# A change to a kernel

A Trainium2 kernel in raw Bass. Each change is traced through the code before it is run; then its result is given, and at the end why.

## The inputs

From the reference program:

~~~python
D_MODEL = 1024
BATCH = 1
SEQ = 256
DEPTH = 1
DEC_BATCH = 8
DEC_SEQ = 1
PAST_LEN = 1024
PAGE_SIZE = 128
HEAD_DIM = 64
NSA_HEADS = 8
NSA_GROUPS = 2
NSA_HPG = NSA_HEADS // NSA_GROUPS
CMP_BLK = 32
CMP_STRIDE = 16
SEL_BLK = 64
N_SEL = 16
WINDOW = 512
MOBA_HEADS = 8
MOBA_BLK = 256
MOBA_TOPK = 3
N_BUCKETS = 32
MAX_DISTANCE = 1024
PEER_HEADS = 8
PEER_N_KEYS = 128
PEER_HALF = 128
PEER_TOPK = 16
N_EXPERTS = PEER_N_KEYS * PEER_N_KEYS
NSA_QB = 64
MOBA_QB = 16
PEER_BLK = 256
DN_ALPHA = (2 * DEPTH) ** 0.25
DN_BETA = (8 * DEPTH) ** -0.25
LN_EPS = 1e-5
NEG = -1e30
SPLIT_SIZES = (NSA_HEADS * HEAD_DIM, 4 * NSA_GROUPS * HEAD_DIM, 2 * NSA_GROUPS * HEAD_DIM,
               3 * NSA_HEADS, MOBA_HEADS * HEAD_DIM, 2 * MOBA_HEADS * HEAD_DIM, 2 * D_MODEL)
N_IN = sum(SPLIT_SIZES)
kernel_name = 'hybrid_nsa_moba_peer_step'
_drawn_inputs = setup_inputs
def setup_inputs(seed: int = 0) -> dict:
    key = jax.random.key(seed)
    ks = jax.random.split(key, 24)
    f32 = jnp.float32
    n_pages = PAST_LEN // PAGE_SIZE
    n_pool = (DEC_BATCH * n_pages * 5) // 4
    win_len = min(WINDOW, PAST_LEN)
    def nrm(k, shape, scale):
        return jax.random.normal(k, shape, f32) * scale
    page_table = jax.random.permutation(ks[5], n_pool)[:DEC_BATCH * n_pages].reshape(DEC_BATCH, n_pages).astype(jnp.int32)
    return {
        'x_prompt': nrm(ks[0], (BATCH, SEQ, D_MODEL), 1.0),
        'x_sample': nrm(ks[1], (DEC_BATCH, DEC_SEQ, D_MODEL), 1.0),
        'cache_nsa': nrm(ks[2], (DEPTH, n_pool, PAGE_SIZE, 4, NSA_GROUPS, HEAD_DIM), 1.0),
        'cache_moba': nrm(ks[3], (DEPTH, n_pool, PAGE_SIZE, 2, MOBA_HEADS, HEAD_DIM), 1.0),
        'state_nsa_win': nrm(ks[4], (DEPTH, DEC_BATCH, win_len, 2, NSA_GROUPS, HEAD_DIM), 1.0),
        'page_table': page_table,
        'w_in': nrm(ks[6], (DEPTH, D_MODEL, N_IN), D_MODEL ** -0.5),
        'nsa_cmp_pe': nrm(ks[7], (DEPTH, 2, CMP_BLK, HEAD_DIM), 0.02),
        'nsa_cmp_w': nrm(ks[8], (DEPTH, 2, CMP_BLK, HEAD_DIM, HEAD_DIM), (CMP_BLK * HEAD_DIM) ** -0.5),
        'w_branch_a': nrm(ks[9], (DEPTH, NSA_HEADS * HEAD_DIM, D_MODEL), (NSA_HEADS * HEAD_DIM) ** -0.5),
        'w_branch_b': nrm(ks[10], (DEPTH, MOBA_HEADS * HEAD_DIM, D_MODEL), (MOBA_HEADS * HEAD_DIM) ** -0.5),
        'w_out': nrm(ks[11], (DEPTH, D_MODEL, D_MODEL), DN_BETA * D_MODEL ** -0.5),
        'ln1_g': 1.0 + nrm(ks[12], (DEPTH, D_MODEL), 0.02),
        'ln1_b': nrm(ks[13], (DEPTH, D_MODEL), 0.02),
        'peer_wq': nrm(ks[14], (DEPTH, D_MODEL, PEER_HEADS * 2 * PEER_HALF), D_MODEL ** -0.5),
        'peer_keys': nrm(ks[15], (DEPTH, PEER_HEADS, 2, PEER_N_KEYS, PEER_HALF), PEER_HALF ** -0.5),
        'peer_u': nrm(ks[16], (DEPTH, N_EXPERTS, D_MODEL), D_MODEL ** -0.5),
        'peer_v': nrm(ks[17], (DEPTH, N_EXPERTS, D_MODEL), DN_BETA),
        'ln2_g': 1.0 + nrm(ks[18], (DEPTH, D_MODEL), 0.02),
        'ln2_b': nrm(ks[19], (DEPTH, D_MODEL), 0.02),
        'rel_bias': nrm(ks[20], (N_BUCKETS, NSA_HEADS + MOBA_HEADS), 0.5),
    }
def setup_inputs(seed=0):
    import zlib
    import numpy as np
    out = dict(_drawn_inputs(seed))
    spreads = {}
    factors = {'nsa_cmp_pe': 3.829, 'ln2_g': 2.91, 'ln2_b': 2.842}
    for name, (base, spread) in spreads.items():
        noise = np.random.default_rng([zlib.crc32(name.encode()), seed]).standard_normal(out[name].shape)
        drawn = base * np.exp(spread * noise) if base else spread * noise
        out[name] = jnp.asarray(drawn.astype(out[name].dtype))
    for name, factor in factors.items():
        out[name] = (out[name] * factor).astype(out[name].dtype)
    return out
~~~

## The kernel

This version passes the check below. Parts that the changes do not touch are left out, as marked.

~~~python
import math
from contextlib import ExitStack
import concourse.bass as bass
from concourse import mybir
F32 = mybir.dt.float32
U32 = mybir.dt.uint32
I32 = mybir.dt.int32
ALU = mybir.AluOpType
ACT = mybir.ActivationFunctionType
AXX = mybir.AxisListType.X
P = 128
D = 1024
KD = D // P
TP = 256
NB = 8
T = TP + NB
HD = 64
NPAIR = 4
PAST = 1024
# ... lines 20 to 22 left out
NCMP_D = PAST // 16 - 1
# ... lines 24 to 27 left out
ROWS = NB * 8
TOPK = 16
NH = 8
T_QA, T_QB, T_KC, T_VC, T_KS, T_VS, T_KW, T_VW, T_KB, T_VB, T_GATE, T_MRG = 0, 4, 8, 9, 10, 11, 12, 13, 14, 18, 22, 23
# ... lines 32 to 34 left out
W_CONV = T_MRG
W_MRG = W_CONV + 2
W_BRANCH = W_MRG + 16
# ... lines 38 to 41 left out
PGRING = 3
PGW = 640
STRIP = 32
# ... lines 45 to 55 left out
C_ID = 0
C_ONE = C_ID + P
C_MASKC = C_ONE + P
C_HM = C_MASKC + 2
C_GSUM = C_HM + 8
C_SELB = C_GSUM + ROWS
# ... lines 62 to 69 left out
C_B24 = C_M24 + 8
C_KRED = C_B24 + 3
C_HMM = C_KRED + 8
C_SELM = C_HMM + 8
NCONST = C_SELM + 8
def ring_slots():
    slots, before, loads, last, count = [], [], [], {}, {}
# ... lines 77 to 87 left out
        last[slot] = n
# ... lines 89 to 98 left out
class Chain:
    def __init__(self, eng, sem):
        self.eng, self.sem, self.base, self.off = eng, sem, 0, 0
# ... lines 102 to 105 left out
    def loose(self, ins):
        self.off += 1
        ins.then_inc(self.sem, 1)
    def settle(self):
        self.eng.wait_ge(self.sem, self.base + self.off)
# ... lines 111 to 116 left out
def hybrid_layer(nc, a):
    ctx = ExitStack()
    with ctx:
        def sb(name, shape, dt=F32):
            return ctx.enter_context(nc.sbuf_tensor(name, shape, dt))
        def sem(name):
            return ctx.enter_context(nc.semaphore(name))
        cst = sb("cst", [P, NCONST])
# ... lines 125 to 131 left out
        ps = ctx.enter_context(nc.psum_tensor("ps", [P, 8, 512], F32))
# ... lines 133 to 136 left out
        small = sb("small", [P, 128])
        ident = cst[:, C_ID:C_ID + P]
        feat = feat_r[:, :].rearrange("p (n t) -> p n t", t=T)
# ... lines 140 to 151 left out
        biasd = big[:, 5376:7426].rearrange("p (m k) -> p m k", m=2)
        win_v = big[:, 8192:12288].rearrange("p (b c d) -> p b c d", b=NB, c=4)
        win_k = big[:, 12288:16384].rearrange("p (b k) -> p b k", b=NB)
        w_out = [big[:, at:at + 4 * D].rearrange("p (n k) -> p n k", n=4) for at in (12288, 8192)]
        pm = big[:, 0:1025]
# ... lines 157 to 159 left out
        pc = big[0:ROWS, 2563:2626]
# ... lines 161 to 163 left out
        pTc = big[0:NCMP_D, 3906:3970]
# ... lines 165 to 168 left out
        kc_dk = sb("kc_dk", [P, NB * NCMP_D])
# ... lines 170 to 172 left out
        vc_dn = x_flat[0:NCMP_D, NKV * P:NKV * P + NB * P].rearrange("p (b c) -> p b c", b=NB)
        o_part = big[:, 7426:7682]
        new_m, own_m, own_n = big[0:NB, 5376:5888], big[0:NB, 5888:6400], big[0:4 * NB, 6400:6528]
        imp, seg, blk = big[0:ROWS, 7682:7745], big[0:ROWS, 7745:7801], big[0:ROWS, 7801:7849]
# ... lines 177 to 181 left out
        vc_dT = xT_r[:, 0:NB * NCMP_D]
        kcx = feat_r[:, T_MRG * T:T_MRG * T + 576].rearrange("p (c g k) -> p c g k", c=2, g=2)
        other = x_flat[:, NKV * P:NKV * P + 2 * NB * NCMP_D].rearrange("p (c b n) -> p c b n", c=2, b=NB)
        other_p = x_flat[:, 2816:2850].rearrange("p (c n) -> p c n", c=2)
        qbd_m = xT_r[:, 0:NB * P].rearrange("p (b j r) -> p b j r", b=NB, j=NPAIR)
        qa_r = sb("qa_r", [P, NB * ROWS])
        qbd_a = qa_r[:, :].rearrange("p (b r) -> p b r", b=NB)
        ez = sb("ez", [P, 2 * ROWS + P])
        gz = sb("gz", [24, ROWS])
# ... lines 191 to 235 left out
        proj_sb, gates_sb = sem("proj_sb"), sem("gates_sb")
# ... lines 237 to 242 left out
        oT_mm, oT_v = sem("oT_mm"), sem("oT_v")
# ... lines 244 to 248 left out
        strips_zero = sem("strips_zero")
        qbd_sb, ez_sb, sd_mm = (sem(n) for n in ("qbd_sb", "ez_sb", "sd_mm"))
        dmax_sb, dexp_sb, imp_rd, imp_mm, pd_sb, pdt_mm, pdt_sb, pnew_mm, pnz_sb = (
            sem(n) for n in ("dmax_sb", "dexp_sb", "imp_rd", "imp_mm", "pd_sb", "pdt_mm", "pdt_sb", "pnew_mm", "pnz_sb"))
# ... lines 253 to 259 left out
        idx_st, idx_go = sem("idx_st"), sem("idx_go")
        uv_in = [sem(f"uv_in{i}") for i in range(SLOTS)]
        dot_sb, v_used, gel_sb = sem("dot_sb"), sem("v_used"), sem("gel_sb")
        ss_out, ss_in = sem("ss_out"), sem("ss_in")
        diag_sb, nm_sb, y_sb, dve_go = sem("diag_sb"), sem("nm_sb"), sem("y_sb"), sem("dve_go")
# ... lines 265 to 272 stand in the diff
        out_w, out_kv, out_y = sem("out_w"), sem("out_kv"), sem("out_y")
        dve_own, pool_own, act_own = sem("dve_own"), sem("pool_own"), sem("act_own")
        block = ctx.enter_context(nc.Block())
        def kind_of(s):
# ... lines 277 to 295 left out
        def _(sp):
            sp.dma_start(xT_r[:, :], a["xT"]).then_inc(xT_in, 16)
            def weight(n):
                if W_BEFORE[n] is not None:
                    sp.wait_ge(w_used, W_BEFORE[n] + 1)
                sp.dma_start(ring[:, W_SLOT[n], :], a["wall"][n]).then_inc(w_in[W_SLOT[n]], 16)
            for n in range(RING):
                weight(n)
            sp.dma_start(cst[:, :], a["consts"]).then_inc(cst_in, 16)
            turns = W_MRG // RING
# ... lines 306 to 310 left out
            for n in range(turns * RING, W_MRG):
                weight(n)
# ... lines 313 to 321 left out
            for half in range(2):
                if half == 0:
                    load_chunk(0, 0, 0, 0, None)
                    sp.dma_start(a["win_sample"][:, 0:511, :], a["win_state"][:, 1:512, :]).then_inc(out_w, 16)
                    sp.wait_ge(w_used, W_MRG)
                    load_chunk(0, 1, 0, 1, None)
                    for n in range(W_MRG, W_MRG + PGRING):
                        weight(n)
                with sp.Fori(1 - half, NB // 2) as i:
                    for r in range(2):
                        load_chunk(0, i * 2 + r, 4 * half, r, i + NB // 2 * half)
            sp.wait_ge(s_sb_, 4 * NPAIR - 1)
# ... lines 334 to 351 stand in the diff
            sp.wait_ge(out_kv, 16 * 9)
            sp.dma_start(x_n[:, 0:2, :], a["x_prompt"].rearrange("(t p) d -> p t d", p=P)).then_inc(x_in, 16)
            sp.dma_start(x_n[0:NB, 2, :], a["x_sample"]).then_inc(x_in, 16)
            sp.dma_start(lnT[:, :, :], a["ln1_T"]).then_inc(lnT_in, 16)
            for c in range(2):
                sp.dma_start(keysT[c], a["keysT"][:, 8 * c:8 * c + 8, :]).then_inc(keys_in, 16)
            for n in range(W_Q, W_Q + 2):
                weight(n)
            for i, nm in enumerate(("ln1_g", "ln1_b", "ln2_g", "ln2_b")):
                sp.dma_start(ln_rows[:, i, :], a[nm].broadcast_to([P, D])).then_inc(ln_in, 16)
            for n in range(W_Q + 2, NW):
                weight(n)
# ... lines 364 to 376 left out
            with nc.allow_non_contiguous_dma(reason="a small re-layout"):
# ... lines 378 to 390 left out
        def _(pool):
# ... lines 392 to 395 left out
            with pool.Fori(0, NB * NPG - 2 * (T_MRG // 2)) as g:
                load_segment(pool, g, ct_in)
            pool.dma_start(bias_p, a["bias_p"].rearrange("p (h k) -> p h k", h=16)).then_inc(bias_in, 16)
            pool.wait_ge(w_used, W_MRG)
            pool.memset(qz[:, :, :, :], 0.0).then_inc(qz_zero, 1)
            pool.dma_start(biasd, a["bias_d"].rearrange("p (m k) -> p m k", m=2)).then_inc(biasd_in, 16)
            pool.dma_start(win_k, a["win_kT"].rearrange("b p k -> p b k")).then_inc(winpg_in, 16)
            pool.dma_start(win_v, a["win_vr"].rearrange("b p c -> p b c")).then_inc(winpg_in, 16)
            pool.wait_ge(qz_zero, 1)
            def stage_q(j, first):
                for m, tile in ((0, T_QA), (1, T_QB)):
                    done = (qza_sb, qzb_sb)[m]
                    if not first:
                        pool.wait_ge(qk_mm, j * 4 + (m - 1))
                    for r in range(2):
                        pool.tensor_copy(qz[r * HD:(r + 1) * HD, m:m + 1, r, :],
                                         feat[r * HD:(r + 1) * HD, bass.ds(j + tile, 1), 0:TP]).then_inc(done, 1)
            pool.wait_ge(proj_sb, T_MRG + 2)
# ... lines 414 to 420 left out
            for r in range(2):
                rows = slice(r * HD, (r + 1) * HD)
                for j in range(NPAIR):
                    st = j * STRIP + r
                    own(pool.tensor_scalar(qm[rows, st:st + (P + 2) * 7 + 1:P + 2], feat[rows, T_QB + j, TP:T], SCALE, None, ALU.mult))
                    st = j + 4 * r
                    own(pool.tensor_scalar(qa_r[rows, st:st + 72 * 7 + 1:72], feat[rows, T_QA + j, TP:T], SCALE, None, ALU.mult))
            own.settle()
            pool.engine_nop().then_inc(qbd_sb, 1)
# ... lines 430 to 460 left out
        def _(act):
            act.sem_inc(proj_sb, 2)
            act.wait_ge(pt_in, 16)
            with act.Fori(0, T_MRG // 2) as i:
                for j in range(2):
                    load_segment(act, i * 2 + (NB * NPG - 2 * (T_MRG // 2) + j), cta_in)
                    act.wait_ge(w_used, i * 2 + (j + 1))
                    nc.scalar.copy(feat[:, bass.ds(i * 2 + j, 1), :], ps[:, j:j + 1, 0:T]).then_inc(proj_sb, 1)
            act.wait_ge(w_used, T_MRG)
            nc.scalar.copy(feat[:, T_GATE, :], ps[:, 0, 0:T]).then_inc(proj_sb, 1)
            act.wait_ge(proj_sb, T_MRG + 2)
            for c in range(2):
                for g in range(2):
                    for r in range(2):
                        nc.scalar.copy(kcx[r * HD:(r + 1) * HD, c, g, 0:TP // 2],
                                       feat[g * HD:(g + 1) * HD, T_KC + c, r:TP:2]).then_inc(kcx_sb, 1)
            nc.scalar.activation(feat[:, T_GATE, :], feat[:, T_GATE, :], ACT.Sigmoid).then_inc(gates_sb, 1)
# ... lines 478 to 494 left out
            for c in range(2):
                act.wait_ge(w_used, W_CONV + c + 1)
                for g in range(2):
# ... lines 498 to 500 left out
                    nc.scalar.copy(other[dst, c, :, :], ps[src, 4 + 2 * c + g, :].rearrange("p (b n) -> p b n", b=NB)[:, :, lo:lo + NCMP_D]
                                   ).then_inc(csh_sb, 1)
            def exps(u, s):
                act.wait_ge(mx_sb, u + 1)
                w = NCMP_P if s == 0 else None
                for t in range(2):
                    for r in range(2):
# ... lines 508 to 513 left out
                        nc.scalar.activation(v, v, ACT.Exp, bias=small[:, 8 * (s % 2) + i:8 * (s % 2) + i + 1],
                                             accum_out=small[:, 8 * (s % 2) + 4 + i:8 * (s % 2) + 5 + i]).then_inc(exp_sb, 1)
# ... lines 516 to 524 left out
                        exps(j * 4 + (s + 1), (s + 1) % 4)
            exps(0, 0)
            with act.Fori(0, NPAIR - 1) as j:
                body(j, False)
            body(NPAIR - 1, True)
# ... lines 530 to 536 stand in the diff
            done = 0
            for i, v in enumerate((pc, pm, psl, pw)):
                for _ in range(EXP_AFTER[i]):
                    merge_copy(done)
                    done += 1
                act.wait_ge(dmax_sb, i + 1)
# ... lines 543 to 555 stand in the diff
                r = P if tt < 2 else NB
                act.wait_ge(var_sb, n + 3)
                nc.scalar.sqrt(stats[0:r, 15:16], stats[0:r, 14:15]).then_inc(std_sb, 1)
            def features(tt):
                act.wait_ge(hT_mm, tt + 1)
# ... lines 561 to 573 left out
            def first_scores(n):
                act.wait_ge(sc0_mm, n + 1)
                at = rest[:, n, :] if n < 2 else scores[:, n * P:(n + 1) * P]
                nc.scalar.copy(at, ps[:, 2 + n % 2, 0:P]).then_inc(sc0_sb, 1)
# ... lines 578 to 600 left out
            def weights(g, q, weight_of, sample=False):
# ... lines 602 to 608 left out
                own.settle()
                for s in range(UNROLL):
                    out, src = (diag[:, q, s, 0:NB], cst[:, C_KRED:C_KRED + NB]) if sample else (diag[:, q, s, :], ident)
# ... lines 612 to 667 left out
        def _(pe):
            mm, tp = nc.tensor.matmul, nc.tensor.transpose
            pe.wait_ge(xT_in, 16)
            def proj_body(it, tiles):
                for j in range(tiles):
                    pe.wait_ge(w_in[j], it * 16 + 16)
                    pe.wait_ge(proj_sb, it * RING + (j + 1))
# ... lines 675 to 681 left out
            pe.wait_ge(proj_sb, T_MRG + 2)
# ... lines 683 to 698 left out
            pe.wait_ge(ct_in, 16 * (NB * NPG - 2 * (T_MRG // 2)))
            pe.wait_ge(cta_in, 16 * 2 * (T_MRG // 2))
            pe.wait_ge(kcx_sb, 8)
            pe.wait_ge(pe_in, 16)
            for c in range(2):
# ... lines 704 to 707 left out
                for i in range(8):
                    w = ring[:, W_SLOT[n], i * P:(i + 1) * P]
                    for g in range(2):
                        mm(ps[:, 4 + 2 * c + g, :].rearrange("p (a n) -> p a n", n=8), w, ct[:, :, c, g, i, :], start=(i == 0), stop=(i == 7))
                    last = mm(ps[:, 1 + c, 0:36].rearrange("p (g n) -> p g n", g=2), w,
# ... lines 713 to 718 left out
            for b in range(NB):
                last = tp(ps[0:NCMP_D, 2 + b // 4, (b % 4) * P:(b % 4 + 1) * P], vc_dT[:, b * NCMP_D:(b + 1) * NCMP_D], ident)
            last.then_inc(vct_mm, 1)
            def keys(s, j):
                if s == 0:
                    return kc_p[:, 0, 0:NCMP_P]
                return feat[:, {1: T_KS, 2: T_KW, 3: T_KB + j}[s], 0:TP]
            def scores(u, j, s):
# ... lines 727 to 734 left out
                for r in range(2):
                    q = qz[:, 1 if s == 3 else 0, r, :]
                    if s == 0:
                        for t in range(2):
                            i = t * 2 + r
                            last = mm(ps[:, bank, i * NCMP_P:(i + 1) * NCMP_P], q[:, t * P:(t + 1) * P], k, start=True, stop=True)
                    else:
                        mm(ps[:, bank, r * TP:(r + 1) * TP], q[:, P:TP], k, start=True, stop=True)
                        last = mm(ps[:, bank + 1, r * P:(r + 1) * P], q[:, 0:P], k[:, 0:P], start=True, stop=True)
# ... lines 744 to 758 left out
            def values(u, j, s):
# ... lines 760 to 764 left out
                for r in range(2):
                    hs = slice(r * HD, (r + 1) * HD)
                    if s == 0:
                        for t in range(2):
                            last = mm(out[:, (t * 2 + r) * HD:(t * 2 + r + 1) * HD], pT[0:NCMP_P, r * 256 + t * P:r * 256 + (t + 1) * P],
# ... lines 770 to 773 left out
                    mm(o1, pT[:, r * 384:r * 384 + P], v(0), start=True, stop=False)
                    mm(o1, pT[:, r * 384 + P:r * 384 + 2 * P], v(1), start=False, stop=True)
                    last = mm(out[:, r * HD:(r + 1) * HD], pT[:, r * 384 + 2 * P:r * 384 + 3 * P], v(0), start=True, stop=True)
                last.then_inc(pv_mm, 1)
            def decode_scores(c):
                half, b = divmod(c, NB)
                if c == 0:
                    pe.wait_ge(qbd_sb, 1)
                if c == NB:
                    pe.wait_ge(kev_sb, 1)
                pe.wait_ge(kv_in[c % 2], 64 * (c // 2 + 1))
                f, l = b == 0, b == NB - 1
                chunk = pages[:, (c % 2) * 4:(c % 2) * 4 + 4, :]
                for j in range(NPAIR):
                    strip = slice(j * STRIP, (j + 1) * STRIP)
                    mm(ps[strip, (5, 7)[half], :], qbd_m[:, b, j, :], chunk[:, :, j * P:(j + 1) * P], start=f, stop=l, tile_position=(0, j * STRIP))
                at = b // 4 * STRIP
                mm(ps[at:at + STRIP, (6, 5)[half], :], qbd_a[:, b, at:at + STRIP], chunk[:, :, 512:640], start=b % 4 == 0, stop=b % 4 == 3,
                   tile_position=(0, at)).then_inc(kv_used[c % 2], 1)
            scores(0, 0, 0)
            pe.wait_ge(vct_sb, 1)
            for u in range(4 * NPAIR):
                if u + 1 < 4 * NPAIR:
                    scores(u + 1, (u + 1) // 4, (u + 1) % 4)
                rows_to_columns(u, u % 4)
# ... lines 799 to 805 stand in the diff
                for i in range(4):
# ... lines 807 to 824 stand in the diff
                if i == 0:
                    pe.wait_ge(xT_in, 32)
                if i >= 2:
                    pe.wait_ge(proj_sb, T_MRG + 2 + (i - 1))
# ... lines 829 to 840 stand in the diff
                tp(ps[:, 2, g * ROWS:(g + 1) * ROWS], psl[:, g * P:(g + 1) * P], cst[0:ROWS, 0:ROWS])
# ... lines 842 to 853 stand in the diff
                mm(ps[0:NB, 3, :], cst[:, C_ZE + 7 - b:C_ZE + 15 - b], sel_m[:, b % 2, :], start=b == 0, stop=b == NB - 1).then_inc(oc_mm, 1)
                if b == 0:
                    for at, t in ((0, T_VS), (2, T_VW)):
                        for g in range(2):
                            mm(ps[0:4 * NB, 2, g * HD:(g + 1) * HD], pnz[:, at + g, :], smp_n[:, t - KV0, g * HD:(g + 1) * HD], start=False, stop=False)
                    mm(ps[0:NB, 3, :], ident[0:NB, 0:NB], new_m, start=False, stop=False)
            for b in range(NB):
# ... lines 861 to 867 stand in the diff
                    for k in range(STRIPS):
                        g = first + k
                        if g % 2 == 0:
                            pe.wait_ge(vp_in[b % 2][g // 2], 32 * (b // 2 + 1))
                        mm(ps[strip[k], moba, :], pTm[:, g, rb], held[:, g, 0:512], start=first == 0, stop=first > 0, tile_position=(0, k * STRIP))
                    for k in range(STRIPS):
                        g = first + k
                        x = mm(ps[strip[k], nsa, 0:P], pTs[:, g, rb], held[:, g, 512:640], start=first == 0, stop=False, tile_position=(0, k * STRIP))
                        if g % 2 == 1:
                            x.then_inc(vp_used[g // 2], 1)
                for k in range(STRIPS):
                    mm(ps[strip[k], nsa, 0:P], pTw[:, k, rb], win_v[:, b, k, :], start=False, stop=k > 0, tile_position=(0, k * STRIP))
                on = ps[strip[0], nsa, 0:P]
# ... lines 881 to 887 stand in the diff
            def branch(n, cols, done):
                w = W_BRANCH + n
                for m in range(2):
                    for k in range(4):
                        last = mm(ps[:, 4 + 2 * (n % 2) + m, cols], ring[:, W_SLOT[w], (m * 4 + k) * P:(m * 4 + k + 1) * P], oT[:, m * 4 + k, cols],
                                  start=(k == 0), stop=(k == 3))
                last.then_inc(done, 1)
            first, others = slice(0, P), slice(P, T)
            for n in range(8):
                w = W_BRANCH + n
# ... lines 898 to 907 left out
            for c in range(2):
                pe.wait_ge(wo_in[c], 16)
                for k in range(KD):
                    last = mm(ps[:, c, :], mT[:, k, first], w_out[c][:, :, k * P:(k + 1) * P], start=(k == 0), stop=(k == KD - 1))
# ... lines 912 to 920 left out
            def features_times(n, cols, done):
                w = W_Q + n
                for k in range(KD):
                    last = mm(ps[:, n % 2, cols], ring[:, W_SLOT[w], k * P:(k + 1) * P], xT[:, k, cols], start=(k == 0), stop=(k == KD - 1))
                last.then_inc(done, 1)
# ... lines 926 to 933 left out
            def first_keys(n):
# ... lines 935 to 937 left out
                mm(ps[:, 2 + n % 2, first], qT2[:, n % 2, first], keys_of(n), start=True, stop=True).then_inc(sc0_mm, 1)
# ... lines 939 to 967 left out
            for n in range(8):
                if n >= 2:
                    pe.wait_ge(mixt_sb, n - 1)
                for k in range(KD):
                    last = mm(ps[:, n % 2, others], w_out[n // 4][:, n % 4, k * P:(k + 1) * P], mT[:, k, others], start=(k == 0), stop=(k == KD - 1))
# ... lines 973 to 1040 left out
        def _(dve):
            own = Chain(dve, dve_own)
            v = nc.vector
            TT, TS, STT = v.tensor_tensor, v.tensor_scalar, v.scalar_tensor_tensor
# ... lines 1045 to 1058 left out
            for r in range(2):
# ... lines 1060 to 1065 left out
                for i, t in ((1, T_KS), (2, T_KW)):
                    own.loose(STT(put(i)[:, 4 * r:4 * r + 4, :], q(T_QA), SCALE,
                        feat[rows, t:t + 1, TP:T].broadcast_to([HD, 4, NB]), ALU.mult, ALU.mult))
            own.loose(TT(gz[:, :].rearrange("p (b h) -> p b h", h=8), feat[0:24, T_GATE, TP:T].unsqueeze(2).broadcast_to([24, NB, 8]),
                   cst[0:24, C_M24:C_M24 + 8].unsqueeze(1).broadcast_to([24, NB, 8]), ALU.mult))
            own.settle()
            v.engine_nop().then_inc(ez_sb, 1)
            for c in range(2):
                dve.wait_ge(csh_sb, 4 * (c + 1))
                half = [slice(g * HD, (g + 1) * HD) for g in range(2)]
                for g in range(2):
                    own.loose(TT(kc_p[half[g], c, :], ps[half[g], 1 + c, 19 * g:19 * g + 17], other_p[half[g], c, :], ALU.add))
                own.settle()
                for g in range(2):
                    dst = (kc_dk[:, :], vc_dT)[c].rearrange("p (b n) -> p b n", b=NB)
                    STT(dst[half[g]], ps[half[g], 4 + 2 * c + g, :].rearrange("p (b n) -> p b n", b=NB)[:, :, g:g + NCMP_D],
                        kc_p[half[g], c, 16:17], other[half[g], c, :, :], ALU.add, ALU.add).then_inc(comp_sb, 1)
                own(TS(kc_p[:, c, 0:NCMP_P], kc_p[:, c, 0:NCMP_P], kc_p[:, c, 16:17], None, ALU.add))
                v.engine_nop().then_inc(comp_sb, 1)
            dve.wait_ge(vct_mm, 1)
            own.loose(v.tensor_copy(vc_pn[:, :], ps[0:NCMP_P, 1, 0:P]))
            for i in range(2):
                own.loose(v.tensor_copy(vc_dn[:, 4 * i:4 * i + 4, :].rearrange("p b c -> p (b c)"), ps[0:NCMP_D, 2 + i, :]))
            own.settle()
            v.engine_nop().then_inc(vct_sb, 1)
            dve.wait_ge(bias_in, 16)
            def add_bias(u, j, s):
# ... lines 1093 to 1096 left out
                buf, mx = s_p[:, b, :], small[:, 8 * b:8 * b + 4]
                if s == 0:
                    for t in range(2):
                        own.loose(STT(buf[:, t * 30:(t + 1) * 30].rearrange("p (r n) -> p r n", r=2),
                            ps[:, bank, t * 30:(t + 1) * 30].rearrange("p (r n) -> p r n", r=2), SCALE,
                            bc_keep[:, :].rearrange("p (t n h) -> p t h n", t=2, h=8)[:, t, bass.ds(j * 2, 2), :], ALU.mult, ALU.add))
                    own.settle()
                    v.tensor_reduce(mx, buf[:, 0:60].rearrange("p (i n) -> p i n", i=4), AXX, ALU.max, negate=True).then_inc(mx_sb, 1)
                    v.engine_nop().then_inc(s_sb_, 1)
                else:
                    h0 = j * 2 + (8 if s == 3 else 0)
                    bias = bias_p[:, bass.ds(h0, 2), :]
                    own.loose(STT(buf[:, 0:512].rearrange("p (r k) -> p r k", r=2), ps[:, bank, :].rearrange("p (r k) -> p r k", r=2), SCALE,
                        bias, ALU.mult, ALU.add))
                    own.loose(STT(buf[:, 512:768].rearrange("p (r k) -> p r k", r=2), ps[:, bank + 1, 0:256].rearrange("p (r k) -> p r k", r=2), SCALE,
                        bias_p[:, bass.ds(h0, 2), P:TP], ALU.mult, ALU.add))
                    own.settle()
                    own(v.tensor_reduce(mx[:, 2:4], buf[:, 0:512].rearrange("p (i n) -> p i n", i=2), AXX, ALU.max, negate=True))
                    v.tensor_reduce(mx[:, 0:2], buf[:, 512:768].rearrange("p (i n) -> p i n", i=2), AXX, ALU.max, negate=True).then_inc(mx_sb, 1)
                    v.engine_nop().then_inc(s_sb_, 1)
            def weigh(u, j, s):
# ... lines 1118 to 1125 left out
                sums, wt = small[:, 8 * b + 4:8 * b + 8], small[:, 16:20]
                if s == 0:
                    own(v.reciprocal(wt, sums))
                    own(TT(wt.rearrange("p (t r) -> p t r", t=2), wt.rearrange("p (t r) -> p t r", t=2),
                           cst[:, C_MASKC:C_MASKC + 2].unsqueeze(2).broadcast_to([P, 2, 2]), ALU.mult))
                else:
                    own(v.reciprocal(wt, sums))
                if s < 3:
                    own(TT(wt.rearrange("p (t r) -> p t r", t=2), wt.rearrange("p (t r) -> p t r", t=2),
# ... lines 1135 to 1139 left out
                if s in (0, 3):
                    TT(out, src, wb, ALU.mult).then_inc(o_sb, 1)
                else:
                    own(TT(o_part[:, :].rearrange("p (t r d) -> p t r d", t=2, r=2), src, wb, ALU.mult))
                    TT(out, out, o_part[:, :].rearrange("p (t r d) -> p t r d", t=2, r=2), ALU.add).then_inc(o_sb, 1)
            def key_half(half):
                dve.wait_ge(kv_used[1], 4 * (half + 1))
                lo = slice(half * 512, (half + 1) * 512)
                mo, se = ps[:, (5, 7)[half], :], ps[0:ROWS, (6, 5)[half], :]
                dve.wait_ge(biasd_in, 16)
                own.loose(v.tensor_reduce(small[:, 48 + 2 * half:50 + 2 * half], mo.rearrange("p (n k) -> p n k", k=256), AXX, ALU.add))
                own.loose(TT(half0[:, 0, :] if half == 0 else pm[:, lo], mo, biasd[:, 1, lo], ALU.add))
                own.loose(TT(half0[0:ROWS, 1, :] if half == 0 else psl[:, lo], se, biasd[0:ROWS, 0, lo], ALU.add))
                if half == 1:
                    own.loose(v.tensor_copy(pm[:, 0:512], half0[:, 0, :]))
                    own.loose(v.tensor_copy(psl[:, 0:512], half0[0:ROWS, 1, :]))
                own.settle()
                v.engine_nop().then_inc(kev_sb, 1)
            add_bias(0, 0, 0)
            for u in range(4 * NPAIR):
# ... lines 1160 to 1162 left out
                if u == NB:
                    key_half(0)
            dve.wait_ge(oT_mm, 1)
            dve.wait_ge(qbd_sb, 1)
            for g in range(4):
                tt, c0 = divmod(g * 4, 8)
# ... lines 1169 to 1189 stand in the diff
            own.loose(TT(pm[:, 1024:1025], small[:, 20:21], biasd[:, 1, 1024:1025], ALU.add))
# ... lines 1191 to 1200 stand in the diff
            own(v.tensor_reduce(blk[:, 0:14], seg[:, :].rearrange("p (n k) -> p n k", k=4), AXX, ALU.add))
            own(v.memset(blk[:, 16:32], 0.0))
            drop_one(R, blk[:, 0:14], 14, blk[:, 17:31], blk[:, 32:46])
            own.loose(TT(psl[:, 0:1024].rearrange("p (n k) -> p n k", k=64), psl[:, 0:1024].rearrange("p (n k) -> p n k", k=64),
                   blk[:, 16:32].unsqueeze(2).broadcast_to([R, 16, 64]), ALU.add))
# ... lines 1206 to 1221 stand in the diff
            own.loose(TS(small[:, 64:72], cst[:, C_HMM:C_HMM + 8], pm[:, 1024:1025], None, ALU.mult))
            for i, p_new in enumerate((psl[:, 1024:1025], pw[:, 512:513])):
# ... lines 1224 to 1229 stand in the diff
                of = ps[:, 7 * half, :].rearrange("p (g j b r) -> p g j b r", g=4, j=NPAIR, r=2)
                for j in range(NPAIR):
                    own.loose(v.tensor_copy(to[:, :, :, j, :], of[:, :, j, 0:NB, :]))
            own.loose(v.tensor_copy(pTs, ps[:, 2, :].rearrange("p (g r) -> p g r", r=ROWS)))
            own.loose(v.tensor_copy(pTw, ps[:, 6, 0:256].rearrange("p (g r) -> p g r", r=ROWS)))
            own.loose(v.tensor_copy(pTc, ps[0:NCMP_D, 6, 256:320]))
# ... lines 1236 to 1242 stand in the diff
            TT(pnz[:, :, :].rearrange("p i (b j) -> p i b j", j=4), sm[0:NB, 104:120].rearrange("p (i j) -> p i j", j=4).unsqueeze(2).broadcast_to([NB, 4, NB, 4]),
               cst[0:NB, C_DIAG:C_DIAG + 8].unsqueeze(1).unsqueeze(3).broadcast_to([NB, 4, NB, 4]), ALU.mult).then_inc(pnz_sb, 1)
            def own_columns(b):
                dve.wait_ge(od_mm, b + 1)
                if b >= 2:
# ... lines 1248 to 1255 stand in the diff
            own.loose(v.tensor_copy(own_n, ps[0:4 * NB, 2, 0:P]))
# ... lines 1257 to 1263 stand in the diff
            def gate_sum(n, cols, done):
                bank = 4 + 2 * (n % 2)
                own.loose(TT(mT[:, n, cols], ps[:, bank, cols], feat[:, T_MRG + n, cols], ALU.mult))
                own.loose(TT(mtmp[:, cols], ps[:, bank + 1, cols], feat[:, T_MRG + 8 + n, cols], ALU.mult))
                own.settle()
                own(TT(mT[:, n, cols], mT[:, n, cols], mtmp[:, cols], ALU.add))
                dve.sem_inc(done, 1)
# ... lines 1271 to 1276 left out
            own.settle()
            v.engine_nop().then_inc(oTd_sb, 1)
            def gate_sum_others(lo, hi):
                for n in range(lo, hi):
                    dve.wait_ge(w_used, W_BRANCH + n + 1)
# ... lines 1282 to 1284 left out
            for c in range(2):
                half = slice(c * 512, (c + 1) * 512)
                dve.wait_ge(out0_mm, c + 1)
                own(STT(x_n[:, 0, half], x_n[:, 0, half], ALPHA, ps[:, c, :], ALU.mult, ALU.add))
                own.loose(v.bn_stats(stats1[:, 0, 6 * c:6 * c + 6], x_n[:, 0, half]))
            own.settle()
            own(v.bn_aggr(mean_var[:, 0, :], stats1[:, 0, :].rearrange("p (a b) -> p a b", a=2)))
            TS(dev1[:, 1, 0:1], mean_var[:, 0, 1:2], EPS, None, ALU.add).then_inc(var_sb, 1)
            gate_sum_others(0, 1)
            dve.wait_ge(std_sb, 1)
            own(v.reciprocal(dev1[:, 1, 0:1], dev1[:, 0, 0:1]))
            TS(x_n[:, 0, :], x_n[:, 0, :], mean_var[:, 0, 0:1], dev1[:, 1, 0:1], ALU.subtract, ALU.mult).then_inc(nrm_sb, 1)
            gate_sum_others(1, 8)
            def mix_others(lo, hi):
                for n in range(lo, hi):
                    dve.wait_ge(mixt_mm, n + 1)
                    cols = slice(n * P, (n + 1) * P)
                    own.loose(STT(x_n[:, 1, cols], x_n[:, 1, cols], ALPHA, ps[:, 2 + n % 2, P:2 * P], ALU.mult, ALU.add))
                    own.loose(STT(x_n[0:NB, 2, cols], x_n[0:NB, 2, cols], ALPHA, ps[0:NB, 2 + n % 2, 2 * P:3 * P], ALU.mult, ALU.add))
                    own.settle()
                    dve.sem_inc(mix_sb, 1)
            def other_stats():
# ... lines 1307 to 1310 left out
                own.settle()
# ... lines 1312 to 1314 left out
                own.settle()
                TS(dev1[:, 1, 1:3], mean_var[:, 1:3, 1], EPS, None, ALU.add).then_inc(var_sb, 1)
            def norm_others():
                dve.wait_ge(std_sb, 2)
                own(v.reciprocal(dev1[:, 1, 1:3], dev1[:, 0, 1:3]))
                for tt in (1, 2):
                    r = P if tt < 2 else NB
                    TS(x_n[0:r, tt, :], x_n[0:r, tt, :], mean_var[0:r, tt, 0:1], dev1[0:r, 1, tt:tt + 1], ALU.subtract, ALU.mult).then_inc(nrm_sb, 1)
            def layer_rows(tt):
                r = P if tt < 2 else NB
                own(TT(x_n[0:r, tt, :], x_n[0:r, tt, :], ln_rows[0:r, 0, :], ALU.mult))
                own(TT(x_n[0:r, tt, :], x_n[0:r, tt, :], ln_rows[0:r, 1, :], ALU.add))
                dve.sem_inc(h_sb, 1)
            norms = [2]
            def layer_norm(tt, g, done, src=None):
# ... lines 1330 to 1334 left out
                own.settle()
                own(v.bn_aggr(stats[0:r, 12:14], stats[0:r, 0:12].rearrange("p (a b) -> p a b", a=2)))
                TS(stats[0:r, 14:15], stats[0:r, 13:14], EPS, None, ALU.add).then_inc(var_sb, 1)
                dve.wait_ge(std_sb, norms[0] + 1)
                norms[0] += 1
                own(v.reciprocal(stats[0:r, 14:15], stats[0:r, 15:16]))
                own(TS(xr, src, stats[0:r, 12:13], stats[0:r, 14:15], ALU.subtract, ALU.mult))
                own(TT(xr, xr, ln_rows[0:r, g, :], ALU.mult))
                TT(xr, xr, ln_rows[0:r, g + 1, :], ALU.add).then_inc(done, 1)
            def find(tt, h, part):
                r, c = (P, 0) if tt < 2 else (ROWS_S, 1)
                halves = range(2)
                gv = best[0:r, c, :]
                carry = lambda: dve.sem_inc(dve_go, 1)
                def largest(k):
                    carry()
                    for i in halves:
                        own.loose(v.max(val[0:r, i, k:k + 8], rest[0:r, i, :]))
                    own.settle()
                    carry()
                    for i in halves:
                        own.loose(v.max_index(idu[0:r, i, k:k + 8], val[0:r, i, k:k + 8], rest[0:r, i, :]))
                    own.settle()
# ... lines 1358 to 1406 left out
            def dot(g, q, turn, hrow):
                if not (isinstance(g, int) and g < GROUPS):
                    dve.wait_ge(gel_sb, g + (1 - GROUPS))
                for s in range(UNROLL):
                    slot = (q % TURN_G) * UNROLL + s
                    dve.wait_ge(uv_in[slot], turn * 16 + 16)
                    v.tensor_tensor_reduce(out=uv_rows[:, slot, 0:D], in0=uv_rows[:, slot, 0:D], in1=hrow, scale=1.0, scalar=0.0,
                                           op0=ALU.mult, op1=ALU.add, accum_out=dots[:, q, s:s + 1]).then_inc(dot_sb, 1)
# ... lines 1415 to 1455 left out
            at = own.base + own.off
# ... lines 1457 to 1466 left out
            at = own.base + own.off
# ... lines 1468 to 1591 left out
~~~

## The check

Each version is built for the chip and then run in the instruction-level simulator with its race detector on. The run must end, and the outputs must be finite and agree with the reference within bounds. A version can fail by a data race, a semaphore race, a deadlock, NaN or inf, wrong values, a read of memory that it has not written, or a refusal by the build. The simulator fills memory that was never written with NaN and refuses most reads of bytes that still belong to an earlier tile.

## Change 1, to the kernel above

~~~diff
--- before.py
+++ after.py
@@ -265,8 +265,11 @@
         nrm_sb, csh_sb = sem("nrm_sb"), sem("csh_sb")
         var_sb, std_sb = sem("var_sb"), sem("std_sb")
         mgate_sb, mixt_mm, mixt_sb, kev_sb = (sem(n) for n in ("mgate_sb", "mixt_mm", "mixt_sb", "kev_sb"))
-        MRG_BANK = [(3, 4)[i % 2] if i < 8 else i % 2 for i in range(16)]
-        EXP_AFTER = (1, 2, 2, 2)
+        MRG_AHEAD = 4
+        MRG_BANK = [(3, 4, 3)[i] if i < 3 else i % 2 for i in range(16)]
+        EXP_AFTER = (0, 0, 1, 1)
+        MRG_BEHIND = [(4,), (5, 6), (7,), (8, 9), (10,), (11, 12), (13,), (14, 15)]
+        win_mm = sem("win_mm")
         brt_mm, m0_sb, out0_mm = (sem(n) for n in ("brt_mm", "m0_sb", "out0_mm"))
         q0_mm, q0_sb, sc0_mm, sc0_sb = (sem(n) for n in ("q0_mm", "q0_sb", "sc0_mm", "sc0_sb"))
         wo_in, lnT_in = [sem("wo_in0"), sem("wo_in1")], sem("lnT_in")
@@ -334,18 +337,19 @@
             sp.dma_start(xT2_flat, a["xT"]).then_inc(xT_in, 16)
             load_values(sp, (0, 2), 0)
             load_values(sp, (0, 2), 1)
-            for n in range(W_MRG + PGRING, W_MRG + 8 + PGRING):
+            for n in range(W_MRG + PGRING, W_MRG + MRG_AHEAD + PGRING):
                 weight(n)
             for b in range(2, NB):
                 load_values(sp, (0, 2), b)
-                if W_MRG + 8 + PGRING + b - 2 < W_BRANCH:
-                    weight(W_MRG + 8 + PGRING + b - 2)
+                for i in MRG_BEHIND[b - 2]:
+                    if W_MRG + i + PGRING < W_BRANCH:
+                        weight(W_MRG + i + PGRING)
             def load_out(c):
                 sp.dma_start(w_out[c], a["wall"][W_OUT + 4 * c:W_OUT + 4 * c + 4].rearrange("n p k -> p n k")).then_inc(wo_in[c], 16)
             sp.wait_ge(od_mm, NB - 1)
             for n in range(W_BRANCH, W_OUT):
                 weight(n)
-            sp.wait_ge(sd_mm, 1)
+            sp.wait_ge(win_mm, 1)
             load_out(0)
             sp.wait_ge(od_mm, NB)
             load_out(1)
@@ -530,7 +534,7 @@
             def merge_copy(i):
                 n = W_MRG + i
                 act.wait_ge(w_used, n + 1)
-                if i < 8:
+                if i < MRG_AHEAD:
                     nc.scalar.copy(feat[:, T_MRG + i, :], ps[:, MRG_BANK[i], 0:T]).then_inc(proj_sb, 1)
                 else:
                     nc.scalar.activation(feat[:, T_MRG + i, :], ps[:, MRG_BANK[i], 0:T], ACT.Sigmoid).then_inc(proj_sb, 1)
@@ -543,13 +547,11 @@
                 rows = P if i == 1 else ROWS
                 nc.scalar.activation(v, v, ACT.Exp, bias=small[0:rows, 32 + i:33 + i],
                                      accum_out=small[0:rows, 36 + i:37 + i]).then_inc(dexp_sb, 1)
-            for i in range(done, 8):
+            for i in range(done, MRG_AHEAD):
                 merge_copy(i)
-            for i in range(2):
-                act.wait_ge(proj_sb, T_MRG + 2 + 8)
-                nc.scalar.activation(feat[:, T_MRG + 4 * i:T_MRG + 4 * i + 4, :], feat[:, T_MRG + 4 * i:T_MRG + 4 * i + 4, :], ACT.Sigmoid
-                                     ).then_inc(mgate_sb, 1)
-            for i in range(8, 16):
+            act.wait_ge(proj_sb, T_MRG + 2 + MRG_AHEAD)
+            nc.scalar.activation(feat[:, T_MRG:T_MRG + MRG_AHEAD, :], feat[:, T_MRG:T_MRG + MRG_AHEAD, :], ACT.Sigmoid).then_inc(mgate_sb, 1)
+            for i in range(MRG_AHEAD, 16):
                 merge_copy(i)
             def deviation(n):
                 tt = n
@@ -799,7 +801,6 @@
                 if u:
                     decode_scores(u - 1)
                 values(u, u // 4, u % 4)
-            decode_scores(15)
             pe.wait_ge(o_sb, 4 * NPAIR)
             for g in range(4):
                 tt, c0 = divmod(g * 4, 8)
@@ -807,18 +808,20 @@
                     last = tp(ps[:, g, i * P:(i + 1) * P],
                               o_n[:, tt, 2 * (c0 + i):2 * (c0 + i) + 2, :].rearrange("p h d -> p (h d)"), ident)
             last.then_inc(oT_mm, 1)
-            pe.wait_ge(oT_v, 1)
+            decode_scores(15)
+            halves = [(b, b // 4 * STRIP) for b in (0, 4, 1, 5, 2, 6, 3, 7)]
+            for b, at in halves:
+                mm(ps[at:at + STRIP, 4, 0:NCMP_D], qbd_a[:, b, at:at + STRIP], kc_dk[:, b * NCMP_D:(b + 1) * NCMP_D], start=b % 4 == 0, stop=b % 4 == 3,
+                   tile_position=(0, at))
+            pe.wait_ge(ez_sb, 1)
+            mm(ps[:, 4, 64:65], ez[:, 2 * ROWS:], cst[:, C_ONE:C_ONE + 1], start=True, stop=True)
+            for i in (1, 2):
+                mm(ps[0:ROWS, 4, 64 + i:65 + i], ez[:, (i - 1) * ROWS:i * ROWS], cst[:, C_ONE:C_ONE + 1], start=True, stop=True)
+            mm(ps[0:ROWS, 4, 72:75], gz[:, :], cst[0:24, C_B24:C_B24 + 3], start=True, stop=True).then_inc(sd_mm, 1)
             pe.wait_ge(winpg_in, 32)
-            for b in range(NB):
-                mm(ps[0:ROWS, 6, :], qbd_a[:, b, :], win_k[:, b, :], start=(b == 0), stop=(b == NB - 1))
-            pe.wait_ge(oT_v, 1)
-            for b in range(NB):
-                last = mm(ps[0:ROWS, 0, 0:NCMP_D], qbd_a[:, b, :], kc_dk[:, b * NCMP_D:(b + 1) * NCMP_D], start=(b == 0), stop=(b == NB - 1))
-            pe.wait_ge(ez_sb, 1)
-            mm(ps[:, 1, 0:1], ez[:, 2 * ROWS:], cst[:, C_ONE:C_ONE + 1], start=True, stop=True)
-            for i in (1, 2):
-                mm(ps[0:ROWS, 1, i:i + 1], ez[:, (i - 1) * ROWS:i * ROWS], cst[:, C_ONE:C_ONE + 1], start=True, stop=True)
-            mm(ps[0:ROWS, 1, 8:11], gz[:, :], cst[0:24, C_B24:C_B24 + 3], start=True, stop=True).then_inc(sd_mm, 1)
+            for b, at in halves:
+                last = mm(ps[at:at + STRIP, 6, :], qbd_a[:, b, at:at + STRIP], win_k[:, b, :], start=b % 4 == 0, stop=b % 4 == 3, tile_position=(0, at))
+            last.then_inc(win_mm, 1)
             def merge_gate(i):
                 n = W_MRG + i
                 pe.wait_ge(w_in[W_SLOT[n]], 16 * W_LOADS[n])
@@ -829,12 +832,13 @@
                 for k in range(KD):
                     last = mm(ps[:, MRG_BANK[i], 0:T], ring[:, W_SLOT[n], k * P:(k + 1) * P], xT2[:, k, :], start=(k == 0), stop=(k == KD - 1))
                 last.then_inc(w_used, 1)
-            for i in range(4):
-                merge_gate(i)
+            pe.wait_ge(oT_v, 1)
             pe.wait_ge(imp_rd, 1)
             mm(ps[0:ROWS, 2, 0:NCMP_D], cst[0:ROWS, C_GSUM:C_GSUM + ROWS], pc, start=True, stop=True).then_inc(imp_mm, 1)
-            for i in range(4, 8):
-                merge_gate(i)
+            merge_gate(0)
+            pe.wait_ge(dmax_sb, 1)
+            merge_gate(1)
+            merge_gate(2)
             pe.wait_ge(pd_sb, 1)
             for g in range(NPG):
                 tp(ps[:, 7 * (g // 4), (g % 4) * P:(g % 4 + 1) * P], pm[:, g * P:(g + 1) * P], ident)
@@ -842,12 +846,12 @@
             for g in range(4):
                 tp(ps[:, 6, g * ROWS:(g + 1) * ROWS], pw[:, g * P:(g + 1) * P], cst[0:ROWS, 0:ROWS])
             tp(ps[0:NCMP_D, 6, 256:320], pc, cst[0:ROWS, 0:ROWS]).then_inc(pdt_mm, 1)
-            mm(ps[0:NB, 1, 16:24], cst[:, C_SELM:C_SELM + 8], small[:, 64:72], start=True, stop=True)
-            mm(ps[0:NB, 1, 24:40], cst[0:ROWS, C_SELB:C_SELB + 8], small[0:ROWS, 72:88], start=True, stop=True).then_inc(pnew_mm, 1)
-            pe.wait_ge(proj_sb, T_MRG + 2 + 8)
+            mm(ps[0:NB, 6, 320:328], cst[:, C_SELM:C_SELM + 8], small[:, 64:72], start=True, stop=True)
+            mm(ps[0:NB, 6, 328:344], cst[0:ROWS, C_SELB:C_SELB + 8], small[0:ROWS, 72:88], start=True, stop=True).then_inc(pnew_mm, 1)
+            merge_gate(3)
+            pe.wait_ge(proj_sb, T_MRG + 2 + 3)
             pe.wait_ge(pdt_sb, 1)
             pe.wait_ge(pnz_sb, 1)
-            pe.wait_ge(strips_zero, 1)
             def add_own(b):
                 pe.wait_ge(od_sb, b + 1)
                 mm(ps[0:4 * NB, 2, 0:P], cst[:, C_ZJ + 28 - 4 * b:C_ZJ + 60 - 4 * b], sel_n[:, b % 2, :], start=b == 0, stop=b == NB - 1)
@@ -861,7 +865,9 @@
                 rb = slice(b * 8, (b + 1) * 8)
                 moba, nsa = 4 + 2 * (b % 2), 5 + 2 * (b % 2)
                 strip = [slice(k * STRIP, k * STRIP + 8) for k in range(STRIPS)]
-                if b >= 2:
+                if b < 2:
+                    pe.wait_ge(strips_zero, b + 1)
+                else:
                     pe.wait_ge(od_sb, b - 1)
                 held = vpages[b % 2]
                 for first in range(0, NPG, STRIPS):
@@ -881,7 +887,8 @@
                 mm(on, pTc[:, rb], vc_dn[:, b, :], start=False, stop=True).then_inc(od_mm, 1)
                 if b:
                     add_own(b - 1)
-                merge_gate(8 + b)
+                for i in MRG_BEHIND[b]:
+                    merge_gate(i)
             add_own(NB - 1)
             pe.wait_ge(od_sb, NB)
             pe.wait_ge(proj_sb, T_MRG + 2 + 16)
@@ -1169,21 +1176,26 @@
                 own.loose(v.tensor_copy(oT[:, c0:c0 + 4, tt * P:(tt + 1) * P], ps[:, g, :].rearrange("p (k t) -> p k t", k=4)))
             own.settle()
             v.engine_nop().then_inc(oT_v, 1)
-            key_half(1)
             R = ROWS
             sm = small[0:R, :]
             dve.wait_ge(sd_mm, 1)
-            own.loose(v.tensor_copy(small[:, 20:21], ps[:, 1, 0:1]))
-            own.loose(v.tensor_copy(sm[:, 21:23], ps[0:R, 1, 1:3]))
-            own(v.tensor_copy(sm[:, 28:31], ps[0:R, 1, 8:11]))
+            own.loose(TT(pc, ps[0:R, 4, 0:NCMP_D], biasd[0:R, 0, 31:1024:16], ALU.add))
+            own.loose(v.tensor_copy(small[:, 20:21], ps[:, 4, 64:65]))
+            own.loose(v.tensor_copy(sm[:, 21:23], ps[0:R, 4, 65:67]))
+            own.loose(v.tensor_copy(sm[:, 28:31], ps[0:R, 4, 72:75]))
+            own.settle()
+            v.tensor_reduce(sm[:, 32:33], pc, AXX, ALU.max, negate=True).then_inc(dmax_sb, 1)
+            key_half(1)
             def drop_one(rows, score, n, mask, tmp):
                 own(v.tensor_reduce(small[0:rows, 44:45], score, AXX, ALU.min))
                 own(TS(tmp, score, small[0:rows, 44:45], None, ALU.is_equal))
                 own(TT(tmp, tmp, cst[0:rows, C_IDX + 1:C_IDX + 1 + n], ALU.mult))
                 own(v.tensor_reduce(small[0:rows, 45:46], tmp, AXX, ALU.max))
                 own(TS(mask, cst[0:rows, C_IDX + 1:C_IDX + 1 + n], small[0:rows, 45:46], NEG, ALU.is_equal, ALU.mult))
-            own(TT(pc, ps[0:R, 0, 0:NCMP_D], biasd[0:R, 0, 31:1024:16], ALU.add))
-            v.tensor_reduce(sm[:, 32:33], pc, AXX, ALU.max, negate=True).then_inc(dmax_sb, 1)
+            dve.wait_ge(dexp_sb, 1)
+            own(v.reciprocal(sm[:, 40:41], sm[:, 36:37]))
+            own(TS(pc, pc, sm[:, 40:41], None, ALU.mult))
+            v.engine_nop().then_inc(imp_rd, 1)
             drop_one(P, small[:, 48:52], 4, small[:, 52:56], small[:, 56:60])
             own.loose(TT(pm[:, 0:1024].rearrange("p (n k) -> p n k", k=256), pm[:, 0:1024].rearrange("p (n k) -> p n k", k=256),
                    small[:, 52:56].unsqueeze(2).broadcast_to([P, 4, 256]), ALU.add))
@@ -1191,10 +1203,6 @@
             own.settle()
             dve.wait_ge(dmax_sb, 1)
             v.tensor_reduce(small[:, 33:34], pm, AXX, ALU.max, negate=True).then_inc(dmax_sb, 1)
-            dve.wait_ge(dexp_sb, 1)
-            own(v.reciprocal(sm[:, 40:41], sm[:, 36:37]))
-            own(TS(pc, pc, sm[:, 40:41], None, ALU.mult))
-            v.engine_nop().then_inc(imp_rd, 1)
             dve.wait_ge(imp_mm, 1)
             own(v.tensor_copy(imp[:, :], ps[0:R, 2, 0:NCMP_D]))
             own(TT(seg[:, :], imp[:, 4:60], imp[:, 3:59], ALU.add))
@@ -1206,16 +1214,18 @@
             own.loose(TT(psl[:, 1024:1025], sm[:, 21:22], biasd[0:R, 0, 1024:1025], ALU.add))
             own.settle()
             v.tensor_reduce(sm[:, 34:35], psl, AXX, ALU.max, negate=True).then_inc(dmax_sb, 1)
+            dve.wait_ge(win_mm, 1)
             own.loose(TT(pw[:, 0:512], ps[0:R, 6, :], biasd[0:R, 0, 512:1024], ALU.add))
             own.loose(TT(pw[:, 512:513], sm[:, 22:23], biasd[0:R, 0, 1024:1025], ALU.add))
             own.settle()
             v.tensor_reduce(sm[:, 35:36], pw, AXX, ALU.max, negate=True).then_inc(dmax_sb, 1)
+            dve.wait_ge(dexp_sb, 2)
+            own.loose(TS(pc, pc, sm[:, 28:29], None, ALU.mult))
+            own(v.reciprocal(small[:, 41:42], small[:, 37:38]))
+            own.loose(TS(pm, pm, small[:, 41:42], None, ALU.mult))
             dve.wait_ge(dexp_sb, 4)
-            own.loose(v.reciprocal(small[:, 41:42], small[:, 37:38]))
             own(v.reciprocal(sm[:, 42:44], sm[:, 38:40]))
             own(TT(sm[:, 42:44], sm[:, 42:44], sm[:, 29:31], ALU.mult))
-            own.loose(TS(pc, pc, sm[:, 28:29], None, ALU.mult))
-            own.loose(TS(pm, pm, small[:, 41:42], None, ALU.mult))
             own.loose(TS(psl, psl, sm[:, 42:43], None, ALU.mult))
             own.loose(TS(pw, pw, sm[:, 43:44], None, ALU.mult))
             own.settle()
@@ -1224,6 +1234,8 @@
                 own.loose(TS(sm[:, 72 + 8 * i:80 + 8 * i], cst[0:R, C_HM:C_HM + 8], p_new, None, ALU.mult))
             own.settle()
             v.engine_nop().then_inc(pd_sb, 1)
+            dve.wait_ge(proj_sb, T_MRG + 2 + 2)
+            v.memset(ps[:, 4:6, :], 0.0).then_inc(strips_zero, 1)
             dve.wait_ge(pdt_mm, 1)
             for half in range(2):
                 to = pTm[:, 4 * half:4 * half + 4, :].rearrange("p g (b j r) -> p g b j r", b=NB, j=NPAIR)
@@ -1236,7 +1248,7 @@
             own.settle()
             v.engine_nop().then_inc(pdt_sb, 1)
             dve.wait_ge(pnew_mm, 1)
-            own(v.tensor_copy(sm[0:NB, 96:120], ps[0:NB, 1, 16:40]))
+            own(v.tensor_copy(sm[0:NB, 96:120], ps[0:NB, 6, 320:344]))
             own.loose(TT(new_m.rearrange("p (m d) -> p m d", m=8), smp_n[:, T_VB - KV0:T_VB - KV0 + 4, :].rearrange("p n (r d) -> p (n r) d", r=2),
                sm[0:NB, 96:104].unsqueeze(2).broadcast_to([NB, 8, HD]), ALU.mult))
             own.settle()
@@ -1248,8 +1260,7 @@
                     dve.wait_ge(oc_mm, b - 1)
                 own(TT(sel_n[:, b % 2, :], ps[:, 5 + 2 * (b % 2), 0:P], cst[:, C_MN:C_MN + P], ALU.mult))
                 TT(sel_m[:, b % 2, :], ps[:, 4 + 2 * (b % 2), :], cst[:, C_MM:C_MM + 512], ALU.mult).then_inc(od_sb, 1)
-            dve.wait_ge(proj_sb, T_MRG + 2 + 8)
-            v.memset(ps[:, 4:8, :], 0.0).then_inc(strips_zero, 1)
+            v.memset(ps[:, 6:8, :], 0.0).then_inc(strips_zero, 1)
             for b in range(NB):
                 own_columns(b)
             dve.wait_ge(oc_mm, NB)
@@ -1257,7 +1268,7 @@
             own.loose(v.tensor_copy(own_m, ps[0:NB, 3, :]))
             own.settle()
             v.engine_nop().then_inc(or_sb, 1)
-            dve.wait_ge(mgate_sb, 2)
+            dve.wait_ge(mgate_sb, 1)
             dve.wait_ge(proj_sb, T_MRG + 2 + 16)
             dve.wait_ge(out_kv, 16 * 9)
             first, others = slice(0, P), slice(P, T)
~~~

### Trace

1. Hunks in the diff's order.
 - Semaphores and constants: MRG_AHEAD=4, MRG_BANK=[3,4,3,1,0,1,...], EXP_AFTER=(0,0,1,1), MRG_BEHIND, new `win_mm`.
 - SP: merge weights regrouped; `load_out(0)` waits `win_mm`.
 - ACT: four raw merge copies, one sigmoid, `mgate_sb` once.
 - PE: `decode_scores(15)` after the oT transposes; compressed scores and small sums in bank 4, window scores in bank 6 by strips; gates regrouped; new tokens' sums from bank 1 to bank 6, columns 320:344; `strips_zero` waited per b; several gates per b.
 - DVE: `pc` before `key_half(1)`, `imp_rd` earlier, `win_mm` wait, scaling split at `dexp_sb` 2, zeroing split into banks 4:6 and 6:8, `sm[96:120]` from bank 6, `mgate_sb` 1.

2. Do the SP loads still cover the merge weights without a cycle? Offsets 0..2 are loaded early. `range(W_MRG + 3, W_MRG + 7)` gives 3,4,5,6. Then b=2 gives 7, b=3 gives 8,9, b=4 gives 10, b=5 gives 11,12, b=6 gives 13, b=7 gives 14,15, all ascending as before. With three slots, weight 7 needs gate 4, which PE issues at its b=0. PE needs weight 7 at b=2. Weights 8,9 need gates 5,6 (b=1) and are used at b=3. Weights 14,15 need gates 11,12 (b=5) and are used at b=7. Weight 6 needs gate 3, which depends on no later SP load. No cycle appears. The slot table is left out; the load order is unchanged.

3. Is `win_k` overwritten too early? `w_out[0]` is `big[:, 12288:16384]`, the same as `win_k`. SP now has `sp.wait_ge(win_mm, 1)`, and `win_mm` is raised by the last window matmul. PE matmuls complete in program order, so all eight have finished. Closed.

4. Do the strip matmuls give the same values? For b=0..3, at=0 and the live columns b*8..b*8+7 lie in 0:32. For b=4..7, at=32 and they lie in 32:64. Order 0,4,1,5,2,6,3,7 starts at 0 and 4 and stops at 3 and 7. The Trainium skill's PSUM page puts the clearing of written bits at bank by 32-partition quadrant, so the interleaved starts do not touch one another. The later `start=True` into `ps[:, 4, 64:65]` clears bits, not data, after both groups ended. Columns 0:63, 64:67 and 72:75 are disjoint and written before `sd_mm`.

5. Is bank 4 free for this? PE has passed `o_sb` at 16, so the prompt outputs have been consumed. The intermediate bank choices are left out. Bank 6 held half 0 of the sparse scores; `key_half(0)` read it and raised `kev_sb`, which PE awaited at c=8. Banks 5 and 7, from decode 15, are read by `key_half(1)` after `kv_used[1]` reaches 8. The oT copies read banks 0..3 meanwhile, and PE waits `oT_v` before using bank 2 or 3.

6. Merge gates: 23+2=25 is the base of `proj_sb`. Gate 0 uses bank 3 after `oT_v`. Gate 1 uses bank 4 after `dmax_sb` 1, which follows the settled reads of bank 4. Gate 2 uses bank 3 after 26, so copy 0 is done. Gate 3 uses bank 1 after 27. Gate 4 uses bank 0 after 28 and after `pdt_sb`, so the transposed columns have been read. Gate 5 reuses bank 1 after 29, including copy 3. Gate 15 waits 39, so copy 13 is done. `add_own` writes bank 3 after 28, copy 2 included.

7. Does ACT wait in a circle? Exp 0 waits `dmax_sb` 1, exp 1 waits 2, copy 0 follows, exp 2, copy 1, exp 3, then copies 2 and 3. DVE reaches maximum 2 with only decode 15 and exp 0 behind it. Maximum 3 needs `imp_mm`, issued before gate 0. `pd_sb` needs exp 3, which needs gates 0 and 1; PE issues both before waiting `pd_sb`. Gate 2 needs copy 0, which precedes exp 2. Copy 3 needs gate 3, issued after `pd_sb`. The chain ends. The sigmoid then waits 29 and `mgate_sb` reaches 1, as DVE asks; gates 4..15 receive sigmoid directly.

8. DVE values. `pc` is normalised after exp 0, read by PE for `imp_mm`, and multiplied by its gate only after `imp_mm` and `dexp_sb` 2. The reciprocal of column 37 follows exp 1 and is settled before `pm` is scaled. `pw` reads bank 6 after `win_mm`. `biasd_in` was already awaited in `key_half(0)`.

9. Zeroing: banks 4:6 are cleared after `proj_sb` 27, so gate 1's copy from bank 4 has finished, and DVE itself read bank 5. Banks 6:8 are cleared after the settled copies and `pnew_mm`. PE waits 1 for banks 4,5 and 2 for banks 6,7. Both increments come from DVE in queue order. Closed.

10. The relocated new-token sums. PE ends its transposes with `tp(ps[0:NCMP_D, 6, 256:320], pc, ...).then_inc(pdt_mm, 1)` and goes straight on to `mm(ps[0:NB, 6, 320:328], ...)` and `mm(ps[0:NB, 6, 328:344], ...)`. DVE waits `pdt_mm` 1 and then copies `ps[:, 6, 0:256]` into `pTw` and `ps[0:NCMP_D, 6, 256:320]` into `pTc`. Is there an order between these reads and the two matmuls? `pnew_mm` is awaited only after those copies are settled and `pdt_sb` is raised. PE waits `pdt_sb` only after both matmuls and gate 3. Neither semaphore closes the window. Columns 0:320 and 320:344 are disjoint, so no byte is shared, but both accesses are in bank 6, partitions 0..31.

11. Could the columns save it? The Trainium skill's PSUM page says a TensorE write and a VectorE read of one bank and quadrant collide even at disjoint columns, and asks for a semaphore guard by bank. The old target was bank 1, while DVE read banks 0, 7, 2 and 6, so this overlap is new. DVE first makes eight copies from banks 0 and 7 and one from bank 2, so the short matmuls may well finish before its first bank 6 read. That is timing, not order.

12. Weighing: loads, counts, gates and zeroing hold on the printed lines. The one open place is bank 6 between `pdt_mm` and `pnew_mm`: PE's writes and DVE's reads share a bank and quadrant with nothing between them. If the check looks only at shared bytes or at real overlap in time, the version would pass. Judged by bank ordering, it is expected to fail first there, as a PSUM bank conflict.

Verdict before the run: it fails with a data race (chance of passing: 42 in 100).

### Result

The version failed with a data race.

~~~text
PsumBankConflict: PSUM bank conflict (core 0): DVE READ(ps) and the earlier PE WRITE(ps) both use PSUM bank 6, partitions 0-31, and nothing orders them: the earlier instruction is PE instruction #688 and engine DVE is only synchronized with PE instructions through #687.
Prior Instruction I-4781 :  PE Matmult out=[dt.float32@ps_set+3392:[[4096, 8], [1, 8]]] in=[dt.float32@small_set+64:[[128, 128], [1, 8]], dt.float32@cst_set+1104:[[1112, 128], [1, 8]]] start_tensor_calc=True stop_tensor_calc=True tile_size=(128, 32) tile_position=(0, 0) 
Current Instruction I-6910 : DVE TensorCopy out=[dt.float32@big_set+3650:[[16384, 128], [1, 256]]] in=[dt.float32@ps_set+3072:[[4096, 128], [1, 256]]]  update:S[dve_own]++1
~~~

## Trying a fix

Step 10 found it. PE #688 is the `small[:, 64:72]` matmul into `ps[0:NB, 6, 320:328]`; DVE's read is the `pTw` copy, synchronized only through #687, the transpose raising `pdt_mm`. The wait for `pnew_mm` must precede the bank 6 reads, covering the second matmul and `pTc` too.

~~~diff
--- before.py
+++ after.py
@@ -1244,9 +1244,9 @@
                     own.loose(v.tensor_copy(to[:, :, :, j, :], of[:, :, j, 0:NB, :]))
             own.loose(v.tensor_copy(pTs, ps[:, 2, :].rearrange("p (g r) -> p g r", r=ROWS)))
+            dve.wait_ge(pnew_mm, 1)
             own.loose(v.tensor_copy(pTw, ps[:, 6, 0:256].rearrange("p (g r) -> p g r", r=ROWS)))
             own.loose(v.tensor_copy(pTc, ps[0:NCMP_D, 6, 256:320]))
             own.settle()
             v.engine_nop().then_inc(pdt_sb, 1)
-            dve.wait_ge(pnew_mm, 1)
             own(v.tensor_copy(sm[0:NB, 96:120], ps[0:NB, 6, 320:344]))
             own.loose(TT(new_m.rearrange("p (m d) -> p m d", m=8), smp_n[:, T_VB - KV0:T_VB - KV0 + 4, :].rearrange("p n (r d) -> p (n r) d", r=2),
~~~

Both small matmuls are finished before DVE first reads bank 6, and PE's next bank 6 write waits for the later zeroing. No deadlock arises: the operands of these matmuls are settled before `pd_sb`, and PE reaches them without waiting for `pdt_sb`. Counts and values stay as they were. The remaining risk is a second fault in the many moved banks, above all the gates and zeroing, but the printed orders hold. Chance of passing: 83 in 100.

The patched version passed the check.

The run confirms that ordering the bank 6 reads after `pnew_mm` clears the reported fault; the patched version was not run on a chip. This cures the fault, since the second small matmul is now finished before the `pTw` copy. That copy is DVE's first read of bank 6 after `pdt_mm`, not its first of all: `key_half(0)` and the sum into `pw` read the bank earlier. It gives up only the overlap of the `pTw` and `pTc` copies with the two matmuls; the copies from banks 0, 7 and 2 may still overlap them. PE could instead raise `pdt_mm` in place of `pnew_mm` on the second small matmul itself, with DVE's wait for `pnew_mm` dropped, so that it counts that matmul's completion; the copies from banks 0, 7 and 2 would then wait for both matmuls too (not run).

## Why change 1 failed

The rule comes from the message and the Trainium skill's PSUM page: a bank and quadrant must be guarded even when the columns are disjoint. Before the change the two small matmuls wrote bank 1, and DVE read that result only after `pnew_mm`. None of the copies between `pdt_mm` and `pnew_mm` touched bank 1, so the late wait was enough.

On a chip, by the same page, an overlap in time raises `PSUM_COLLISION` and can corrupt the read. Eight copies from banks 0 and 7 and one from bank 2 come first, so an overlap is unlikely, but nothing excludes it (not run).

The trace in hindsight. Steps 10 and 11 decided it, and they hold. The result settles step 12's doubt: the checker asks for an order by bank and partitions, not for shared bytes. Steps 2 and 5 leaned in part on the left-out slot table and bank choices. The patched version keeps the loads, gates and split zeroing, so the check raised no objection to them there.

To carry over. When matmul outputs move into a PSUM bank that another engine also uses, check that each TensorE write to that bank and quadrant is ordered before or after each of that engine's accesses there, whichever columns they touch. Where the writes come first, the semaphore that a reader waits on must cover the last of them, not merely the last write to the columns it reads; a later write is safe if it waits for the read.
